# A change to a kernel

A Trainium2 kernel in raw Bass. Each change is traced through the code before it is run; then its result is given, and at the end why.

## The inputs

From the reference program:

~~~python
D_MODEL = 2048
BATCH = 1
SEQ = 256
DEPTH = 1
CHUNK = 64
NORM_EPS = 1e-6
RET_HEADS = 4
RET_DK = 256
RET_DV = 256
RET_QK = RET_HEADS * RET_DK
RET_WIDTH = RET_HEADS * RET_DV
ROPE_BASE = 10000.0
RWKV_HEAD = 64
RWKV_WIDTH = D_MODEL // 2
RWKV_HEADS = RWKV_WIDTH // RWKV_HEAD
DECAY_LORA = 64
AAA_LORA = 64
GATE_LORA = 128
RWKV_COLS = 3 * RWKV_WIDTH + DECAY_LORA + AAA_LORA + GATE_LORA
RWKV_GN_EPS = 64e-5
IN_COLS = 2 * RET_QK + 2 * RET_WIDTH + RWKV_COLS + 2 * D_MODEL
PEER_HEADS = 8
PEER_NKEYS = 128
PEER_NEXPERTS = PEER_NKEYS * PEER_NKEYS
PEER_DQ = 256
PEER_TOPK = 16
PEER_BLOCK = 128
kernel_name = 'hybrid_retention_rwkv7_peer_block'
_drawn_inputs = setup_inputs
def setup_inputs(seed: int = 0) -> dict:
    key = jax.random.key(seed)
    ks = jax.random.split(key, 32)
    f32 = jnp.float32
    L = DEPTH
    def nrm(k, shape, scale):
        return jax.random.normal(k, shape, f32) * scale
    return {
        'x': nrm(ks[0], (BATCH, SEQ, D_MODEL), 1.0),
        'norm1_w': 1.0 + nrm(ks[1], (L, D_MODEL), 0.02),
        'w_in': nrm(ks[2], (L, D_MODEL, IN_COLS), D_MODEL ** -0.5),
        'ret_gn_w': 1.0 + nrm(ks[3], (L, RET_WIDTH), 0.02),
        'ret_gn_b': nrm(ks[4], (L, RET_WIDTH), 0.02),
        'rwkv_mix': jax.random.uniform(ks[5], (L, RWKV_COLS), f32),
        'rwkv_w0': jax.random.uniform(ks[6], (L, RWKV_WIDTH), f32, -6.0, -1.0),
        'rwkv_w_up': nrm(ks[7], (L, DECAY_LORA, RWKV_WIDTH), 0.5 * DECAY_LORA ** -0.5),
        'rwkv_a0': nrm(ks[8], (L, RWKV_WIDTH), 0.1),
        'rwkv_a_up': nrm(ks[9], (L, AAA_LORA, RWKV_WIDTH), 0.5 * AAA_LORA ** -0.5),
        'rwkv_g_up': nrm(ks[10], (L, GATE_LORA, RWKV_WIDTH), GATE_LORA ** -0.5),
        'rwkv_k_k': 0.85 + nrm(ks[11], (L, RWKV_WIDTH), 0.02),
        'rwkv_k_a': 1.0 + nrm(ks[12], (L, RWKV_WIDTH), 0.02),
        'rwkv_r_k': nrm(ks[13], (L, RWKV_HEADS, RWKV_HEAD), 0.1),
        'rwkv_ln_w': 1.0 + nrm(ks[14], (L, RWKV_WIDTH), 0.02),
        'rwkv_ln_b': nrm(ks[15], (L, RWKV_WIDTH), 0.02),
        'w_ret_branch': nrm(ks[16], (L, RET_WIDTH, D_MODEL), RET_WIDTH ** -0.5),
        'w_rwkv_branch': nrm(ks[17], (L, RWKV_WIDTH, D_MODEL), RWKV_WIDTH ** -0.5),
        'w_out': nrm(ks[18], (L, D_MODEL, D_MODEL), D_MODEL ** -0.5),
        'norm2_w': 1.0 + nrm(ks[19], (L, D_MODEL), 0.02),
        'peer_w_q': nrm(ks[20], (L, D_MODEL, PEER_HEADS * PEER_DQ), D_MODEL ** -0.5),
        'peer_keys_1': nrm(ks[21], (L, PEER_NKEYS, PEER_DQ // 2), (PEER_DQ // 2) ** -0.5),
        'peer_keys_2': nrm(ks[22], (L, PEER_NKEYS, PEER_DQ // 2), (PEER_DQ // 2) ** -0.5),
        'peer_u': nrm(ks[23], (L, PEER_NEXPERTS, D_MODEL), D_MODEL ** -0.5),
        'peer_v': nrm(ks[24], (L, PEER_NEXPERTS, D_MODEL), 0.5),
        'final_norm_w': 1.0 + nrm(ks[25], (D_MODEL,), 0.02),
    }
def setup_inputs(seed=0):
    import zlib
    import numpy as np
    out = dict(_drawn_inputs(seed))
    spreads = {}
    factors = {'ret_gn_w': 23.422,
     'ret_gn_b': 23.303,
     'rwkv_w_up': 2.842,
     'rwkv_k_k': 39.667,
     'rwkv_k_a': 3.047,
     'rwkv_ln_w': 26.243,
     'rwkv_ln_b': 24.122,
     'final_norm_w': 20.214,
     'norm2_w': 7.912}
    for name, (base, spread) in spreads.items():
        noise = np.random.default_rng([zlib.crc32(name.encode()), seed]).standard_normal(out[name].shape)
        drawn = base * np.exp(spread * noise) if base else spread * noise
        out[name] = jnp.asarray(drawn.astype(out[name].dtype))
    for name, factor in factors.items():
        out[name] = (out[name] * factor).astype(out[name].dtype)
    return out
~~~

## The kernel

This version passes the check below. Parts that the changes do not touch are left out, as marked.

~~~python
import numpy as np
import concourse.bass as bass
from concourse import mybir
from contextlib import ExitStack
P = 128
TOK = 256
DM = 2048
KC = DM // P
HEADS = 4
NE = 16384
BLOCKS = NE // P
TOPK = 16
# ... lines 13 to 15 left out
NCONST = 2048
# ... lines 17 to 29 left out
U0, V0 = 276, 532
U_SPLIT = {"p_split": (0, 2), "d_split": (1, 3)}
V_SPLIT = {"p_split": (0, 2), "d_split": (1, 3)}
UPAIRS = BLOCKS // 2
# ... lines 34 to 41 left out
RK_AT, BLOCKS_MM, BLOCKS_OUT, V_AT = 40, (40, 43), (42, 45), 47
SPARSE = 32
DT = TOK - SPARSE
GATE_TURNS = DT // 8
FIRST_EXP_AT, EXP_AT, PICKED_AT, GATE_AT = 13, 28, 30, UPAIRS - 1 - GATE_TURNS
EARLY = 2 * GATE_AT
# ... lines 48 to 57 stand in the diff
    def link(self, ins):
        self.n += 1
        ins.then_inc(self.sem, 1)
        self.eng.wait_ge(self.sem, self.offset + self.n)
def run_loop(eng, first, count, body, peel=1):
    for i in range(first, first + peel):
        body(i)
    if first + peel < count:
        with eng.Fori(first + peel, count) as i:
            body(i)
def wait_past(eng, sem, value):
    if not (isinstance(value, int) and value <= 0):
        eng.wait_ge(sem, value)
def hybrid_block_kernel(nc, a):
    f32, f32r, u32 = mybir.dt.float32, mybir.dt.float32r, mybir.dt.uint32
    ALU, ACT, AX = mybir.AluOpType, mybir.ActivationFunctionType, mybir.AxisListType
    ds = bass.ds
    ctx = ExitStack()
    with ctx:
# ... lines 77 to 82 left out
        S = Sems()
        big = sb("big", [P, P, TOK])
        act_both = sb("act_both", [P, KC, 2, TOK], f32r)
        act_hi, act_lo = act_both[:, :, 0, :], act_both[:, :, 1, :]
        raw = sb("raw", [P, 4, 1024])
        w_hi = sb("w_hi", [P, 2, 1024], f32r)
        w_lo = sb("w_lo", [P, 2, 1024], f32r)
        cst = sb("cst", [P, NCONST])
# ... lines 91 to 95 left out
        PS = ctx.enter_context(nc.psum_tensor("PS", [P, 8, 512], f32))
        x1_dram = nc.dram_tensor("x1_scratch", [TOK, DM], f32, kind="Internal").ap()
        ident = cst[:, IDENT:IDENT + P]
# ... lines 99 to 106 left out
        def Z(lo, hi):
            return big[:, lo:hi, :]
        def flat(ap):
            return ap.rearrange("p c n -> p (c n)")
# ... lines 111 to 119 left out
        def per_token(name, lo=0, n=None):
# ... lines 121 to 136 left out
        part = small[:, 66:72].rearrange("p (t k) -> p t k", t=2)
# ... lines 138 to 145 left out
        L6, X, Xt = rows8(74), rows8(58), rows8(66)
# ... lines 147 to 175 left out
        def copy_block(q, off, part):
            dst = blk_off if off else blk_in
            at = 32 * ((q % 2) ^ off)
            return dst[32 * q:32 * q + 32, 16 * part:16 * part + 16], blocks_ps[32 * q:32 * q + 32, :, 1, at:at + 32]
# ... lines 180 to 183 left out
        eg = extra[:, 0:768].rearrange("p (w n) -> p w n", w=3)
        hotA = cst[:, S1MASK:S1MASK + 1024].rearrange("p (n e) -> p n e", n=8)
        hotB = [cst[:, S1MASK + 1024:S1MASK + 1536].rearrange("p (n e) -> p n e", n=4),
# ... lines 187 to 204 stand in the diff
            return ap[:, 1024 * w:1024 * w + 1024]
        block = ctx.enter_context(nc.Block())
        def seg_loop(eng, name, body, peel=1):
# ... lines 208 to 221 left out
        gated = [flat(Z(82 + 16 * tt, 98 + 16 * tt)) for tt in range(2)]
# ... lines 223 to 237 left out
        def split_done(stage, it, k, halves):
            of = U_SPLIT if stage == "u" else V_SPLIT
            name = "p_split" if k in of["p_split"] else "d_split"
            before = 0 if stage == "u" else UPAIRS * 2 * len(U_SPLIT[name])
            return S[name], it * (2 * len(of[name])) + (before + 2 * of[name].index(k) + halves)
# ... lines 243 to 245 left out
        def _(sp):
# ... lines 247 to 327 left out
            v_rows = a["peer_v"][0].rearrange("(b e) n -> b e n", e=P)
            sp.wait_ge(S["x2T_done"], 4)
            for q in range(4):
                sp.dma_start(xw[32 * q:32 * q + 32, :], flat(Z(106, 114))[0:SPARSE, :]).then_inc(S["xw_in"], 16)
            sp.dma_start(inv_high, a["norm2_w"][0].partition_broadcast(P)).then_inc(S["xw_in"], 16)
            def load_ids():
                sp.wait_ge(S["picked"], 1)
                sp.wait_ge(S["ids"], 1)
                for q in range(4):
                    cols = slice(32 * q, 32 * q + 32)
                    sp.dma_start(ids[cols, :], big[0:SPARSE, 104, cols].bitcast(u32)).then_inc(S["ids_in"], 16)
                    sp.dma_start(sgate[cols, :], big[0:SPARSE, 94, cols]).then_inc(S["ids_in"], 16)
            def load_u(it):
                for k in range(4):
                    if isinstance(it, int) and it == 0:
                        sp.wait_ge(S["unit_split"], 2 * (U0 + k) - 6)
                    else:
                        sp.wait_ge(*split_done("u", it - 1, k, 2))
                    sp.dma_start(raw[:, k, :], a["peer_u_t"][ds(it * 2 + k // 2, 1), k % 2]
                                 .rearrange("a p n -> p (a n)")).then_inc(S[f"raw_in{k}"], 16)
# ... lines 348 to 384 stand in the diff
                for h in range(2):
                    own = slice(64 * h, 64 * h + 64)
                    last = pe.matmul(out[own], w[own], x[own], start=start, stop=stop)
                return last
            def mm2(bank, wh, wl, kc, start, stop):
                if stop:
                    pe.matmul(PS[:, bank, 0:TOK], wl, act_hi[:, kc, :], start=False, stop=False)
# ... lines 392 to 395 left out
            def project(name, between=None):
                u0, g0, ng, ku, koff = SEG[name]
                def body(t, g, m, j):
# ... lines 399 to 401 left out
                    for kq in range(ku):
# ... lines 403 to 405 left out
                        for hh in range(2):
                            pe.wait_ge(S["unit_split"], m * 8 + 2 * slot + hh + 1)
                            for c in (2 * hh, 2 * hh + 1):
                                kc = koff + 4 * kq + c
                                for jj in range(2):
                                    cols = slice(c * 256 + jj * P, c * 256 + (jj + 1) * P)
                                    first, last_k = kq == 0 and c == 0, kq == ku - 1 and c == 3
                                    wh, wl = w_hi[:, slot % 2, cols], w_lo[:, slot % 2, cols]
                                    last = mm2(2 * par + jj, wh, wl, kc, first, last_k)
                            last.then_inc(S["half_used"], 1)
# ... lines 416 to 418 left out
            def token_unit(base, kq, ku, koff, bank, halves=(0, 1)):
                slot, m = kq % 4, base + kq // 4
                for hh in halves:
                    kc = koff + 2 * kq + hh
                    cols = slice(hh * 512, (hh + 1) * 512)
                    first, last_k = kq == 0 and hh == 0, kq == ku - 1 and hh == 1
# ... lines 425 to 477 left out
            def rwkv_between(unit):
# ... lines 479 to 500 left out
                if unit in BLOCKS_MM:
                    part = BLOCKS_MM.index(unit)
# ... lines 503 to 691 left out
            for tt in range(2):
                for q in range(4):
                    for c in range(4):
                        j = 4 * q + c
                        last = pe.matmul(PS[:, 4 * (1 - tt) + q, c * P:(c + 1) * P], big[:, 32 + j, tt * P:(tt + 1) * P],
# ... lines 697 to 714 stand in the diff
                wait_past(pe, S[f"gated{par}"], i)
                for t in range(4):
# ... lines 717 to 727 left out
            for w, src in enumerate((90, 92, 94)):
                for tt in range(2):
                    last = pe.transpose(PS[:, 6 + w // 2, (w % 2) * 256 + tt * P:(w % 2) * 256 + (tt + 1) * P],
                                        big[:, src + tt, 0:P], ident)
            last.then_inc(S["egT"], 1)
            with pe.Fori(PICKED_AT, GATE_AT) as it:
                u_blocks(it)
            pe.wait_ge(S["eg_done"], 2)
            u_blocks(GATE_AT, 0)
# ... lines 737 to 782 stand in the diff
                if hh == 0:
                    act.wait_ge(S[f"raw_in{slot}"], m * 16 + 16)
                if not first:
                    act.wait_ge(S["half_used"], m * 8 + (2 * slot - 3 + hh))
                act.activation(w_hi[:, slot % 2, hh * 512:(hh + 1) * 512], raw[:, slot, hh * 512:(hh + 1) * 512],
                               ACT.Copy).then_inc(S["unit_hi"], 1)
            def split_seg(name, evac=None, between=None, follow=None):
                u0, g0, ng, ku, _ = SEG[name]
                def body(t, g, m, j):
                    for kq in range(ku):
                        slot = unit_slot(ku, j, kq)
                        first = name == "main_rwkv" and isinstance(t, int) and t == 0 and j == 0 and kq < 2
# ... lines 795 to 801 left out
                        if kq == 1 and evac and not (isinstance(g, int) and g == 0):
                            act.wait_ge(S["half_used"], m * 8 + (4 * j if ku == 2 else 0))
# ... lines 804 to 809 left out
                if evac and name not in ("main_rwkv", "main_ret"):
                    act.wait_ge(S["half_used"], 2 * (u0 + ng * ku))
                    evac(ng - 1, (g0 + ng - 1) % 2)
            def split_tokens(name, evac=None, between=None, carried=None, ready=0):
                u0, g0, ng, ku, _ = SEG[name]
                def body(g, base, j):
                    for kq in range(ku):
                        for hh in range(0 if g == FIRST_GROUP[name] and kq < ready else 2):
                            hi(base + kq // 4, kq % 4, hh)
                        if kq == 1 and g == FIRST_GROUP[name]:
                            if carried:
                                act.wait_ge(S["half_used"], base * 8)
# ... lines 822 to 882 left out
            def rwkv_between(unit):
# ... lines 884 to 925 left out
                if unit in BLOCKS_OUT:
                    part = BLOCKS_OUT.index(unit)
# ... lines 928 to 1021 left out
            act.wait_ge(S["half_used"], 2 * SEG["wq"][0])
            square_new(3, 0)
            act.wait_ge(S["kT_done"], 1)
            act.activation(keysT, PS[:, 7, 0:256], ACT.Copy).then_inc(S["keysT"], 1)
            norm(xs, xn, 1)
            split_seg("wq")
            def u_hi(it, k):
                for hh in range(2):
                    hi(it + U0 // 4, k, hh)
            u_hi(0, 0)
            u_hi(0, 1)
            for tt in range(2):
                act.wait_ge(S["s_done"], tt + 1)
# ... lines 1035 to 1047 stand in the diff
                    row = hotA[:, 4 * par + t, :]
                    last = act.activation(row, row, ACT.Copy, scale=eg[:, 2, ds(i * 8 + (SPARSE + 4 * par + t), 1)])
                last.then_inc(S[f"hot{par}"], 1)
            def u_blocks(it):
                for k in range(4):
                    if not (isinstance(it, int) and it == 0 and k < 2):
# ... lines 1054 to 1079 left out
            with act.Fori(EXP_AT, GATE_AT) as it:
# ... lines 1081 to 1083 left out
            u_turn(1)
            with act.Fori(2, GATE_TURNS) as i:
                u_turn(i)
# ... lines 1087 to 1116 stand in the diff
                               accum_out=part_last[:, tt, q:q + 1]).then_inc(S["norm_sum"], 1)
# ... lines 1118 to 1128 stand in the diff
            root_last(1)
            for tt in range(2):
                act.wait_ge(S["norm_rstd"], 3 + tt)
                act.wait_ge(S["weighted"], tt + 1)
                y = flat(Z(24 + 8 * tt, 28 + 8 * tt))
                act.activation(y, y, ACT.Copy, scale=rstd[:, tt:tt + 1]).then_inc(S["normed"], 1)
        @block.gpsimd
        def _(pool):
# ... lines 1137 to 1162 left out
            for dst, src, done, n in ((X, XD, "x_in", 1), (Xt, XDt, "xt_in", 2)):
                pool.wait_ge(S["xd"], n)
                for q in range(4):
                    pool.tensor_copy(quadrant(dst, q), src[32 * q:32 * q + 32]).then_inc(S[done], 1)
                pool.wait_ge(S[done], 4)
            def low_parts(stage, it, of, m):
                for k in of["p_split"]:
                    for hh in range(2):
                        pool.wait_ge(S["unit_hi"], 8 * m + (2 * k + hh + 1))
                        cols = slice(hh * 512, (hh + 1) * 512)
                        pool.tensor_tensor(w_lo[:, k % 2, cols], raw[:, k, cols], w_hi[:, k % 2, cols].bitcast(f32),
                                           ALU.subtract).then_inc(S["p_split"], 1)
            def gather(t):
# ... lines 1176 to 1179 left out
                if t >= PICK_TILES:
                    pool.wait_ge(S["used"], 2 * PICK_TILES)
# ... lines 1182 to 1184 left out
            def add_sparse(q):
                if q == 0:
                    pool.wait_ge(S["used"], 4 * PICK_TILES)
                else:
                    pool.wait_ge(S["rows_added"], 16 * q)
                pool.dma_start(x1_dram[0:SPARSE, :], sparse_out[32 * q:32 * q + 32, :], accum_op=ALU.add).then_inc(S["rows_added"], 16)
            for g in range(2 * UPAIRS):
                for t in range(2 * PICK_TILES):
                    if USED_AT[t] - 2 == g:
# ... lines 1194 to 1200 stand in the diff
                pool.tensor_tensor(flat(Z(24 + 8 * tt, 28 + 8 * tt)), flat(Z(8 * tt, 8 * tt + 4)), flat(Z(16, 20)), ALU.mult).then_inc(S["weighted"], 1)
        @block.vector
        def _(dve):
            ch = Chain(dve, S["dve_chain"])
            link = ch.link
            def lo(m, slot, hh, done="unit_split"):
                dve.wait_ge(S["unit_hi"], m * 8 + 2 * slot + hh + 1)
                cols = slice(hh * 512, (hh + 1) * 512)
                dve.tensor_tensor(w_lo[:, slot % 2, cols], raw[:, slot, cols], w_hi[:, slot % 2, cols].bitcast(f32),
                                  ALU.subtract).then_inc(S[done], 1)
            def split_seg(name, evac=None, between=None):
                u0, g0, ng, ku, _ = SEG[name]
                def body(t, g, m, j):
                    for kq in range(ku):
# ... lines 1215 to 1222 left out
                        if kq == 1 and evac and not (isinstance(g, int) and g == 0):
                            dve.wait_ge(S["half_used"], m * 8 + (4 * j if ku == 2 else 0))
# ... lines 1225 to 1228 left out
                if evac and name not in ("main_rwkv", "main_ret"):
                    dve.wait_ge(S["half_used"], 2 * (u0 + ng * ku))
                    evac(ng - 1, (g0 + ng - 1) % 2)
            def split_tokens(name, evac=None, between=None, later=None, carried=None, carried_later=None, ready=0):
                u0, g0, ng, ku, _ = SEG[name]
                def body(g, base, j):
                    for kq in range(ku):
                        for hh in range(0 if g == FIRST_GROUP[name] and kq < ready else 2):
                            lo(base + kq // 4, kq % 4, hh)
                        if kq == 1 and g == FIRST_GROUP[name]:
                            if carried:
                                dve.wait_ge(S["half_used"], base * 8)
# ... lines 1241 to 1282 left out
            def evac_sum(base):
                def evac(g, par):
                    dst = big[:, base + 2 * g:base + 2 * g + 2, :] if isinstance(g, int) else big[:, ds(g * 2 + base, 2), :]
# ... lines 1286 to 1302 left out
            def mix(z, d, m, n, seen, done):
# ... lines 1304 to 1307 left out
                first = Z(z, z + n)[:, :, 0:1]
# ... lines 1309 to 1420 left out
            shift, decay, late, inverse = shift_steps(), decay_steps(), late_steps(), inverse_steps()
# ... lines 1422 to 1424 left out
            def rwkv_between(unit):
# ... lines 1426 to 1437 left out
                if unit in BLOCKS_OUT:
                    part = BLOCKS_OUT.index(unit)
# ... lines 1440 to 1572 left out
            def evac_ret(g, par):
                if g == 0:
                    dve.wait_ge(S["proj_evac"], SEG["ret"][1])
                for tt in range(2):
                    cols = gated[tt][:, g * 512:(g + 1) * 512]
                    last = dve.tensor_tensor(cols, PS[:, 2 * par + tt, :], cols, ALU.mult)
                last.then_inc(S["proj_evac"], 1)
            def evac_rwkv(g, par):
                for tt in range(2):
                    cols = gated[tt][:, 2048 + g * 512:2048 + (g + 1) * 512]
# ... lines 1583 to 1596 left out
            def evac_out(g, par):
                if g == 0:
                    dve.wait_ge(S["x_again"], 16)
                for tt in range(2):
                    x1 = flat(Z(90 + 8 * tt, 98 + 8 * tt))[:, g * 512:(g + 1) * 512]
# ... lines 1602 to 1635 left out
            def pick_steps():
# ... lines 1637 to 1639 left out
                for tt in range(2):
# ... lines 1641 to 1677 left out
                    dve.tensor_tensor(top, top, sums[:, 8 * tt:8 * tt + 8].unsqueeze(2).broadcast_to([P, 8, 16]),
                                      ALU.subtract).then_inc(S["topm"], 1)
# ... lines 1680 to 1686 left out
            def u_lo(it, k):
                for hh in range(2):
                    lo(it + U0 // 4, k, hh, "d_split")
            def gate_in(i, par):
                g = G[:, :, 8 * i + 4 * par:8 * i + 4 * par + 4]
# ... lines 1692 to 1700 stand in the diff
                wait_past(dve, S[f"g_mm{par}"], i)
                dve.tensor_tensor(hotB[par], bc(iota_ps, 4), bc(eg[:, 1, ds(i * 8 + (SPARSE + 4 * par), 4)], P, 2), ALU.is_equal)
            def hot_e1(i, par):
                dve.tensor_tensor(hotA[:, 4 * par:4 * par + 4, :], bc(iota_ps, 4), bc(eg[:, 0, ds(i * 8 + (SPARSE + 4 * par), 4)], P, 2),
                                  ALU.is_equal).then_inc(S[f"hot{par}"], 1)
            def sparse_step(g, w):
                if g not in USED_AT:
                    return
                t = USED_AT.index(g)
                j, half = t % PICK_TILES, slice(1024 * w, 1024 * w + 1024)
                if w == 0:
                    dve.wait_ge(S[f"landed{t % LANDS}"], 16 * (t // LANDS + 1))
                if t < PICK_TILES:
                    row = land_u[t % LANDS][:, half]
                    dve.tensor_tensor_reduce(row, row, xw[:, half], 1.0, 0.0, ALU.mult, ALU.add, dots[:, w, j:j + 1]).then_inc(S["used"], 1)
                    return
                row = land_v[t % LANDS][:, half]
                if j == 0:
                    dve.tensor_scalar(sparse_out[:, half], row, dots[:, 1, j:j + 1], None, ALU.mult).then_inc(S["used"], 1)
                else:
                    dve.wait_ge(S["used"], 2 * t + w - 1)
                    dve.scalar_tensor_tensor(sparse_out[:, half], row, dots[:, 1, j:j + 1], sparse_out[:, half], ALU.mult, ALU.add).then_inc(S["used"], 1)
# ... lines 1723 to 1728 stand in the diff
                        hot_e2(i, par)
                        hot_e1(i, par)
                    if not first:
                        late_in(i - 1, par)
                    for k in U_SPLIT["d_split"]:
                        if k // 2 == par:
                            u_lo(i + GATE_AT, k)
                    sparse_step(i + GATE_AT, par)
            def u_step(unit):
                it, k = unit // 4, unit % 4
                if k in U_SPLIT["d_split"]:
# ... lines 1740 to 1745 stand in the diff
                link(dve.tensor_tensor(xw[:, half], xw[:, half], inv_high[:, half], ALU.mult))
            def expert_ids():
                dve.wait_ge(S["picked"], 1)
                dve.scalar_tensor_tensor(big[0:SPARSE, 104, 0:P].bitcast(u32), big[0:SPARSE, 90, 0:P], float(P), big[0:SPARSE, 92, 0:P],
                                         ALU.mult, ALU.add).then_inc(S["ids"], 1)
# ... lines 1751 to 1771 left out
            turns = 4 * (GATE_AT - PICKED_AT - 1)
            for n in range(turns):
                u_step(4 * PICKED_AT + 4 + n)
                at, end = (EARLY + (BLOCKS - EARLY) * m // turns for m in (n, n + 1))
# ... lines 1776 to 1816 stand in the diff
                dve.tensor_scalar(ss[:, tt:tt + 1], ss[:, tt:tt + 1], 1.0 / DM, NORM_EPS, ALU.mult, ALU.add).then_inc(S["norm_mean"], 1)
            def finish(tt):
                dve.wait_ge(S["norm_root"], 3 + tt)
                dve.reciprocal(rstd[:, tt:tt + 1], rstd[:, tt:tt + 1]).then_inc(S["norm_rstd"], 1)
# ... lines 1821 to 1835 stand in the diff
def shape_constants():
    c = np.zeros((P, NCONST), np.float32)
# ... lines 1838 to 1881 left out
~~~

## The check

Each version is built for the chip and then run in the instruction-level simulator with its race detector on. The run must end, and the outputs must be finite and agree with the reference within bounds. A version can fail by a data race, a semaphore race, a deadlock, NaN or inf, wrong values, a read of memory that it has not written, or a refusal by the build. The simulator fills memory that was never written with NaN and refuses most reads of bytes that still belong to an earlier tile.

## Change 1, to the kernel above

~~~diff
--- before.py
+++ after.py
@@ -48,10 +48,10 @@
 PICK_TILES = TOPK * 8 * SPARSE // P
 DOT_AT = [18 + 2 * t for t in range(6)] + list(range(29, GATE_AT))
 DOT_AT += [GATE_AT + 27 * t // (PICK_TILES - len(DOT_AT)) for t in range(PICK_TILES - len(DOT_AT))]
-MAC_AT = [66 + 8 * t // 5 for t in range(PICK_TILES)]
+MAC_AT = [66 + 8 * t // 5 for t in range(17)] + [100 + 5 * t // 4 for t in range(PICK_TILES - 17)]
 USED_AT = DOT_AT + MAC_AT
 LANDS = 3
-IDS_AT, ADD_AT, FINAL_AT = 15, 118, 54
+IDS_AT, ADD_AT, FINAL_AT = 15, 119, 24
 class Chain:
     def __init__(self, eng, sem):
         self.eng, self.sem, self.n, self.offset = eng, sem, 0, 0
@@ -187,18 +187,20 @@
                 onehot2[:, :].rearrange("p (n e) -> p n e", n=4)]
         late_out = [cst[:, SIN:SIN + DT], extra[:, 768:768 + DT]]
         G = big.rearrange("p a b -> p (a b)")[:, 0:BLOCKS * DT].rearrange("p (e n) -> p e n", n=DT)
-        act2 = act_both.rearrange("p c w n -> p (c w n)")[:, 0:4 * DT].rearrange("p (s w n) -> p s w n", s=2, w=2)
+        act2 = act_both.rearrange("p c w n -> p (c w n)")[:, 0:8 * DT].rearrange("p (s w n) -> p s w n", s=4, w=2)
         xw, inv_high = flat(inv[:, 0:2, :]), flat(inv[:, 2:4, :])
         tails = [flat(Z(112, 120)), flat(Z(120, 128))]
         land_u, land_v, sparse_out = [inv_high, *tails], [inv_high, tails[0], xw], tails[1]
         ids, sgate = vec[:, 0:32].bitcast(u32), vec[:, 32:64]
         dots = vec[:, 64:128].rearrange("p (w j) -> p w j", w=2)
-        out_T = Z(64, 80)
+        out_T = [cst[:, 256:256 + 8 * DT].rearrange("p (c n) -> p c n", c=8), flat(Z(64, 72))[:, 0:8 * DT].rearrange("p (c n) -> p c n", c=8)]
+        odd_tiles = xw[:, 0:8 * DT].rearrange("p (c w n) -> p c w n", c=4, w=2)
         part_last = small[:, 34:42].rearrange("p (t k) -> p t k", t=2)
-        def v_bank(j):
-            return PS[:, j // 2, (j % 2) * DT:(j % 2 + 1) * DT]
-        def v_both(bank):
-            return PS[:, bank, 0:2 * DT].rearrange("p (t n) -> p t n", t=2)
+        rows_of = [(SPARSE, SPARSE + P), (SPARSE + P, TOK)]
+        def pair_bank(bank):
+            return PS[:, bank, 0:2 * DT].rearrange("p (w n) -> p w n", w=2)
+        def summed(bank):
+            return PS[:, bank, 0:2 * DT].rearrange("p (w n) -> p n w", w=2)
         def rowof(at):
             return G[:, at, :] if isinstance(at, int) else G[:, ds(at, 1), :].rearrange("p a n -> p (a n)")
         def cols_of(ap, w):
@@ -348,37 +350,44 @@
             run_loop(sp, 0, IDS_AT, load_u)
             load_ids()
             run_loop(sp, IDS_AT, UPAIRS - IDS_AT + IDS_AT, load_u, 0)
-            def load_v(it):
+            def load_v(h, it):
                 for k in range(4):
-                    if isinstance(it, int) and it == 0:
+                    if h == 0 and isinstance(it, int) and it == 0:
                         sp.wait_ge(*split_done("u", UPAIRS - 1, k, 2))
                     else:
-                        sp.wait_ge(*split_done("v", it - 1, k, 2))
-                    sp.dma_start(raw[:, k, :], v_rows[ds(it * 2 + k // 2, 1), :, (k % 2) * 1024:(k % 2 + 1) * 1024]
+                        sp.wait_ge(*split_done("v", it + (h * (BLOCKS // 4) - 1), k, 2))
+                    sp.dma_start(raw[:, k, :], v_rows[ds(it * 4 + k, 1), :, h * 1024:(h + 1) * 1024]
                                  .rearrange("a e n -> e (a n)")).then_inc(S[f"raw_in{k}"], 16)
-            run_loop(sp, 0, FINAL_AT, load_v)
-            sp.wait_ge(S["half_used"], 2 * (V0 + 2 * 28))
+            run_loop(sp, 0, BLOCKS // 4, lambda it: load_v(0, it))
+            run_loop(sp, 0, FINAL_AT, lambda it: load_v(1, it))
+            sp.wait_ge(S["half_used"], 2 * (V0 + BLOCKS + 28))
             for piece in range(12):
                 if piece == 8:
                     sp.wait_ge(S["rows_added"], 16 * 4)
                 if piece % 2 == 0:
-                    load_v(FINAL_AT + piece // 2)
+                    load_v(1, FINAL_AT + piece // 2)
                 part, q = piece // 4, piece % 4
+                cols = slice(q * 512, (q + 1) * 512)
                 if part == 0:
-                    sp.dma_start(flat(Z(16 + 2 * q, 18 + 2 * q)),
-                                 a["final_norm_w"][q * 512:(q + 1) * 512].partition_broadcast(P)).then_inc(S["fw_in"], 16)
+                    sp.dma_start(flat(Z(16 + 2 * q, 18 + 2 * q)), a["final_norm_w"][cols].partition_broadcast(P)).then_inc(S["fw_in"], 16)
                 else:
-                    tt = 2 - part
-                    sp.dma_start(flat(Z(8 * tt + 2 * q, 8 * tt + 2 * q + 2)),
-                                 x1_dram[tt * P:(tt + 1) * P, q * 512:(q + 1) * 512]).then_inc(S["x1_in"], 16)
-            for it in range(FINAL_AT + 6, BLOCKS // 2):
-                load_v(it)
+                    x1 = flat(Z(8 * (part - 1) + 2 * q, 8 * (part - 1) + 2 * q + 2))
+                    lo_, hi_ = rows_of[part - 1]
+                    sp.dma_start(x1[0:hi_ - lo_, :], x1_dram[lo_:hi_, cols]).then_inc(S["x1_in"], 16)
+                    if part == 2:
+                        sp.dma_start(x1[hi_ - lo_:P, :], x1_dram[0:SPARSE, cols]).then_inc(S["x1_in"], 16)
+            for it in range(FINAL_AT + 6, BLOCKS // 4):
+                load_v(1, it)
             for tt in range(2):
                 for h in (1, 0):
                     sp.wait_ge(*((S["normed"], 3 + tt) if h == 0 else (S["y_ready"], tt + 1)))
                     cols = slice(1024 * h, 1024 * h + 1024)
-                    sp.dma_start(a["out"][0, tt * P:(tt + 1) * P, cols], flat(Z(24 + 8 * tt, 32 + 8 * tt))[:, cols]).then_inc(S["stored"], 16)
-            sp.wait_ge(S["stored"], 64)
+                    y = flat(Z(24 + 8 * tt, 32 + 8 * tt))
+                    lo_, hi_ = rows_of[tt]
+                    sp.dma_start(a["out"][0, lo_:hi_, cols], y[0:hi_ - lo_, cols]).then_inc(S["stored"], 16)
+                    if tt == 1:
+                        sp.dma_start(a["out"][0, 0:SPARSE, cols], y[hi_ - lo_:P, cols]).then_inc(S["stored"], 16)
+            sp.wait_ge(S["stored"], 96)
         @block.tensor
         def _(pe):
             def per_head(out, w, x, start=True, stop=True):
@@ -697,18 +706,17 @@
                                          keysT[:, (j % 2) * P:(j % 2 + 1) * P], start=True, stop=True)
                 last.then_inc(S["s_done"], 1)
             def um(it, k):
-                out = PS[:, 4 + k // 2, 0:DT]
+                bank = 4 + k // 2
                 for hh in range(2):
                     if k % 2 == 0 and hh == 0:
-                        wait_past(pe, S[f"gelu{k // 2}"], it)
+                        wait_past(pe, S[f"gelu{k // 2}"], 2 * it - 1)
                     pe.wait_ge(S["unit_hi"], it * 8 + (2 * U0 + 2 * k + hh + 1))
                     chunks = [((k % 2) * 8 + 4 * hh + c, slice((4 * hh + c) * P, (4 * hh + c + 1) * P)) for c in range(4)]
                     for kc, cols in chunks:
-                        pe.matmul(out, w_hi[:, k % 2, cols], act_hi[:, kc, SPARSE:TOK], start=kc == 0, stop=False)
-                        pe.matmul(out, w_hi[:, k % 2, cols], act_lo[:, kc, SPARSE:TOK], start=False, stop=False)
+                        pe.matmul(pair_bank(bank), w_hi[:, k % 2, cols], act_both[:, kc, :, SPARSE:TOK], start=kc == 0, stop=False)
                     pe.wait_ge(*split_done("u", it, k, hh + 1))
                     for kc, cols in chunks:
-                        last = pe.matmul(out, w_lo[:, k % 2, cols], act_hi[:, kc, SPARSE:TOK], start=False, stop=kc == 15)
+                        last = pe.matmul(PS[:, bank, 0:DT], w_lo[:, k % 2, cols], act_hi[:, kc, SPARSE:TOK], start=False, stop=kc == 15)
                     last.then_inc(S["half_used"], 1)
             def gates_mm(i, par):
                 pe.wait_ge(S[f"hot{par}"], 2 * i + 2)
@@ -737,46 +745,68 @@
             with pe.Fori(1, GATE_TURNS) as i:
                 u_blocks(i + GATE_AT, i)
             u_blocks(BLOCKS // 2 - 1, GATE_TURNS)
-            def vm(it, k, first=False, final=False):
-                b = k // 2
-                if k % 2 == 0:
-                    pe.wait_ge(S["act2_split"], it * 2 + (b + 1))
+            def bank_free(h, j):
+                if h == 1:
+                    pe.wait_ge(S["out_odd" if j % 2 else "out_even"], j // 2 + 1)
+                elif j == 0:
+                    pe.wait_ge(S["hot1"], 2 * GATE_TURNS)
+                elif j in (4, 5):
+                    pe.wait_ge(S[f"gelu{j - 4}"], 2 * UPAIRS)
+                elif j in (6, 7):
+                    pe.wait_ge(S[f"gated{j - 6}"], GATE_TURNS)
+            def vm(h, it, k, first=False):
+                pe.wait_ge(S["act2_split"], it * 4 + (h * BLOCKS + k + 1))
                 for hh in range(2):
-                    tiles = [(8 * (k % 2) + 4 * hh + t, slice((4 * hh + t) * P, (4 * hh + t + 1) * P)) for t in range(4)]
-                    pe.wait_ge(S["unit_hi"], it * 8 + (2 * V0 + 2 * k + hh + 1))
+                    tiles = [(4 * hh + t, slice((4 * hh + t) * P, (4 * hh + t + 1) * P)) for t in range(4)]
+                    pe.wait_ge(S["unit_hi"], it * 8 + (2 * (V0 + h * BLOCKS) + 2 * k + hh + 1))
                     for j, cols in tiles:
-                        if first and j == 0:
-                            pe.wait_ge(S["hot1"], 2 * GATE_TURNS)
-                        if first and j in (8, 10):
-                            pe.wait_ge(S[f"gelu{(j - 8) // 2}"], UPAIRS)
-                        if first and j in (12, 14):
-                            pe.wait_ge(S[f"gated{(j - 12) // 2}"], GATE_TURNS)
-                        for w in range(2):
-                            pe.matmul(v_bank(j), w_hi[:, k % 2, cols], act2[:, b, w, :], start=first and j % 2 == 0 and w == 0, stop=False)
-                    pe.wait_ge(*split_done("v", it, k, hh + 1))
+                        if first:
+                            bank_free(h, j)
+                        pe.matmul(pair_bank(j), w_hi[:, k % 2, cols], act2[:, k], start=first, stop=False)
+                    pe.wait_ge(*split_done("v", it + h * (BLOCKS // 4), k, hh + 1))
                     for j, cols in tiles:
-                        last = pe.matmul(v_bank(j), w_lo[:, k % 2, cols], act2[:, b, 0, :], start=False, stop=final and j % 2 == 1)
-                        if final and j % 2:
-                            last.then_inc(S["tile_done"], 1)
-                    if not final:
-                        last.then_inc(S["half_used"], 1)
-                    elif 2 * (k % 2) + hh > 0:
-                        turn_rows(2 * (k % 2) + hh - 1)
+                        last = pe.matmul(PS[:, j, 0:DT], w_lo[:, k % 2, cols], act2[:, k, 0, :], start=False, stop=False)
+                    last.then_inc(S["half_used"], 1)
             def turn_rows(q):
-                pe.wait_ge(S["out_even"], q + 1)
-                pe.wait_ge(S["out_odd"], q + 1)
-                for tt in range(2):
+                bank, of = 2 * q, out_T[q // 2]
+                if q < 2:
+                    pe.wait_ge(S["out_even"], 4 + 2 * q + 2)
+                    pe.wait_ge(S["odd_sum"], 4)
+                else:
+                    pe.wait_ge(S["out_even"], 4 + (6 if q == 2 else 8))
+                for tt, (lo_, hi_) in enumerate(rows_of):
                     for c in range(4):
-                        last = pe.transpose(PS[:, 2 * q + tt, c * P:(c + 1) * P], out_T[:, 4 * q + c, tt * P:(tt + 1) * P], ident)
+                        last = pe.transpose(PS[0:hi_ - lo_, bank + tt, c * P:(c + 1) * P], of[:, 4 * (q % 2) + c, lo_ - SPARSE:hi_ - SPARSE], ident)
                     last.then_inc(S["rows_T"], 1)
-            def v_pair(it, first=False, final=False):
-                for k in range(4):
-                    vm(it, k, first and k < 2, final and k >= 2)
-            v_pair(0, first=True)
-            with pe.Fori(1, BLOCKS // 2 - 1) as it:
-                v_pair(it)
-            v_pair(BLOCKS // 2 - 1, final=True)
-            turn_rows(3)
+            def last_units(h):
+                it = BLOCKS // 4 - 1
+                for j in range(8):
+                    cols, halves = slice(j * P, (j + 1) * P), j // 4 + 1
+                    for k in (2, 3):
+                        if j == 0:
+                            pe.wait_ge(S["act2_split"], h * BLOCKS + 4 * it + k + 1)
+                        if j % 4 == 0:
+                            pe.wait_ge(S["unit_hi"], 2 * (V0 + h * BLOCKS + 4 * it + k) + halves)
+                        pe.matmul(pair_bank(j), w_hi[:, k % 2, cols], act2[:, k], start=False, stop=False)
+                    for k in (2, 3):
+                        if j % 4 == 0:
+                            pe.wait_ge(*split_done("v", it + h * (BLOCKS // 4), k, halves))
+                        last = pe.matmul(PS[:, j, 0:DT], w_lo[:, k % 2, cols], act2[:, k, 0, :], start=False, stop=k == 3)
+                    last.then_inc(S["tile_done"], 1)
+                    if h == 1 and j in (2, 4, 6):
+                        turn_rows((j - 2) // 2)
+                if h == 1:
+                    turn_rows(3)
+            for h in range(2):
+                def v_blocks(it, first=False, final=False):
+                    for k in range(2 if final else 4):
+                        vm(h, it, k, first and k == 0)
+                    if final:
+                        last_units(h)
+                v_blocks(0, first=True)
+                with pe.Fori(1, BLOCKS // 4 - 1) as it:
+                    v_blocks(it)
+                v_blocks(BLOCKS // 4 - 1, final=True)
         @block.scalar
         def _(act):
             def hi(m, slot, hh, first=False):
@@ -1035,13 +1065,12 @@
                 act.activation(flat(Z(74 + 8 * tt, 82 + 8 * tt)).rearrange("p (q n) -> p q n", q=4), PS[:, 4 - 4 * tt:8 - 4 * tt, :],
                                ACT.Copy).then_inc(S["sc_copied"], 1)
             def gelu(it, b):
-                act.wait_ge(S["half_used"], it * 8 + (2 * U0 + 4 * b + 4))
-                act.activation(rowof(2 * it + b if isinstance(it, int) else it * 2 + b), PS[:, 4 + b, 0:DT], ACT.Gelu).then_inc(S[f"gelu{b}"], 1)
+                act.wait_ge(S[f"gelu{b}"], 2 * it + 1)
+                dst = rowof(2 * it + b if isinstance(it, int) else it * 2 + b)
+                act.activation(dst, dst, ACT.Gelu).then_inc(S[f"gelu{b}"], 1)
             def late_gelu(i, b):
-                act.wait_ge(S["half_used"], i * 8 + (2 * U0 + 8 * GATE_AT + 4 * b + 4))
-                if not (isinstance(i, int) and i == 0):
-                    act.wait_ge(S["late"], i * 2 + (b - 1))
-                act.activation(late_out[b], PS[:, 4 + b, 0:DT], ACT.Gelu).then_inc(S[f"gelu{b}"], 1)
+                act.wait_ge(S[f"gelu{b}"], 2 * i + (2 * GATE_AT + 1))
+                act.activation(late_out[b], late_out[b], ACT.Gelu).then_inc(S[f"gelu{b}"], 1)
             def hot_gate(i, par):
                 act.wait_ge(S[f"hot{par}"], 2 * i + 1)
                 for t in range(4):
@@ -1087,30 +1116,42 @@
             u_turn(GATE_TURNS)
             act.wait_ge(S["gated0"], GATE_TURNS)
             act.wait_ge(S["gated1"], GATE_TURNS)
-            def v_hi(it):
+            def odd_out(j):
+                act.wait_ge(S["tile_done"], j + 1)
+                act.activation(odd_tiles[:, j // 2], pair_bank(j), ACT.Copy).then_inc(S["out_odd"], 1)
+            def v_hi(h, it):
                 for k in range(4):
-                    b = k // 2
-                    if k % 2 == 0:
-                        if isinstance(it, int) and it == 0 and b == 0:
-                            act.wait_ge(S["half_used"], 2 * V0 - 2)
+                    u = it * 4 + (V0 + h * BLOCKS + k)
+                    start = isinstance(it, int) and it == 0
+                    if start and h == 0:
+                        act.wait_ge(S["half_used"], 2 * V0 - 2)
+                    elif start and h == 1 and k >= 2:
+                        act.wait_ge(S["tile_done"], 8)
+                    else:
+                        act.wait_ge(S["half_used"], u * 2 - 6)
+                    act.activation(act2[:, k, 0, :], rowof(4 * it + k if isinstance(it, int) else it * 4 + k), ACT.Copy).then_inc(S["act2_hi"], 1)
+                    for hh in range(2):
+                        if start and h == 1 and k < 2:
+                            if k == 0:
+                                odd_out(4 * hh + 1)
+                                if hh == 0:
+                                    odd_out(3)
+                            act.wait_ge(S["tile_done"], 4 * hh + 4)
+                            hi(it + (V0 + h * BLOCKS) // 4, k, hh, True)
                         else:
-                            act.wait_ge(S["half_used"], it * 8 + 2 * (V0 + 2 * b - 2))
-                        act.activation(act2[:, b, 0, :], rowof(2 * it + b if isinstance(it, int) else it * 2 + b), ACT.Copy).then_inc(S["act2_hi"], 1)
-                    for hh in range(2):
-                        hi(it + V0 // 4, k, hh)
-                    if isinstance(it, int) and it == 0 and k == 0:
+                            hi(it + (V0 + h * BLOCKS) // 4, k, hh)
+                    if start and h == 0 and k == 0:
                         late_gelu(GATE_TURNS, 1)
-                    if isinstance(it, int) and it == 0 and k == 1:
                         act.wait_ge(S["topm"], 3)
                         act.activation(dots[:, 0, :], dots[:, 0, :], ACT.Gelu).then_inc(S["gexp"], 1)
                         sqrt_table()
-            run_loop(act, 0, EARLY // 2, v_hi)
+                    if start and h == 1 and k == 0:
+                        odd_out(7)
+            run_loop(act, 0, EARLY // 4, lambda it: v_hi(0, it))
             act.wait_ge(S["late"], BLOCKS - EARLY)
-            with act.Fori(EARLY // 2, BLOCKS // 2) as it:
-                v_hi(it)
-            def odd_out(bank):
-                act.wait_ge(S["tile_done"], bank + 1)
-                act.activation(out_T[:, 2 * bank:2 * bank + 2, SPARSE:TOK], v_both(bank), ACT.Copy).then_inc(S["out_odd"], 1)
+            with act.Fori(EARLY // 4, BLOCKS // 4) as it:
+                v_hi(0, it)
+            run_loop(act, 0, BLOCKS // 4, lambda it: v_hi(1, it))
             def square_last(tt, q):
                 act.wait_ge(S["res_done"], 1 + 2 * q + tt)
                 act.activation(flat(Z(40 + 4 * q + 2 * tt, 42 + 4 * q + 2 * tt)), flat(Z(8 * tt + 2 * q, 8 * tt + 2 * q + 2)), ACT.Square,
@@ -1118,11 +1159,9 @@
             def root_last(tt):
                 act.wait_ge(S["norm_mean"], 3 + tt)
                 act.activation(rstd[:, tt:tt + 1], ss[:, tt:tt + 1], ACT.Sqrt).then_inc(S["norm_root"], 1)
-            for q in range(4):
-                odd_out(2 * q + 1)
-                if q > 0:
-                    square_last(0, q - 1)
-                    square_last(1, q - 1)
+            for q in range(3):
+                square_last(0, q)
+                square_last(1, q)
             square_last(0, 3)
             root_last(0)
             square_last(1, 3)
@@ -1194,7 +1233,13 @@
                         gather(t)
                 if ADD_AT <= g < ADD_AT + 4:
                     add_sparse(g - ADD_AT)
+                if g == 97:
+                    for j in (1, 3, 5, 7):
+                        pool.wait_ge(S["out_odd"], j // 2 + 1)
+                        pool.tensor_tensor(out_T[0][:, j, :], odd_tiles[:, j // 2, 0, :], odd_tiles[:, j // 2, 1, :], ALU.add).then_inc(S["odd_sum"], 1)
                 low_parts("u" if g < UPAIRS else "v", g % UPAIRS, U_SPLIT if g < UPAIRS else V_SPLIT, U0 // 4 + g)
+                if g == 97:
+                    pool.wait_ge(S["odd_sum"], 4)
             pool.wait_ge(S["fw_in"], 64)
             for tt in range(2):
                 pool.wait_ge(S["res_done"], 3 + tt)
@@ -1692,9 +1737,12 @@
                 dve.wait_ge(S[f"g_mm{par}"], i + 1)
                 wait_past(dve, S["late"], 2 * i + par)
                 dve.tensor_tensor(g, PS[:, 6 + par, :].rearrange("p (t e) -> p e t", t=4), g, ALU.mult).then_inc(S[f"gated{par}"], 1)
+            def usum(it, b, late=True):
+                dve.wait_ge(S["half_used"], it * 8 + (2 * U0 + 4 * b + 4))
+                dve.tensor_reduce(late_out[b] if late else G[:, 2 * it + b, :], summed(4 + b), AX.X, ALU.add).then_inc(S[f"gelu{b}"], 1)
             def late_in(i, b):
                 rows = rowof(2 * i + (EARLY + b))
-                dve.wait_ge(S[f"gelu{b}"], i + (GATE_AT + 1))
+                dve.wait_ge(S[f"gelu{b}"], 2 * i + (2 * GATE_AT + 2))
                 dve.wait_ge(S[f"gated{b}"], i + 1 if isinstance(i, int) and i < GATE_TURNS or not isinstance(i, int) else GATE_TURNS)
                 dve.tensor_tensor(rows, rows, late_out[b], ALU.mult).then_inc(S["late"], 1)
             def hot_e2(i, par):
@@ -1723,6 +1771,7 @@
             def gate_turn(i):
                 first, final = (isinstance(i, int) and i == at for at in (0, GATE_TURNS))
                 for par in range(2):
+                    usum(i + (GATE_AT - 1), par, not first)
                     if not first:
                         gate_in(i - 1, par)
                     if not final:
@@ -1740,6 +1789,8 @@
                     u_lo(it, k)
                 if k % 2:
                     sparse_step(it, k // 2)
+                if unit >= 4 and k % 2 == 0:
+                    usum(it - 1, k // 2, False)
             def scale_rows(w):
                 half = slice(1024 * w, 1024 * w + 1024)
                 dve.wait_ge(S["xw_in"], 16 * 5)
@@ -1776,41 +1827,50 @@
                 last = dve.memset(G[:, at:end, :], 1.0)
             link(last)
             gate_turn(0)
-            dve.wait_ge(S["gelu0"], GATE_AT)
-            dve.wait_ge(S["gelu1"], GATE_AT)
+            dve.wait_ge(S["gelu0"], 2 * GATE_AT)
+            dve.wait_ge(S["gelu1"], 2 * GATE_AT)
             gate_turn(1)
             for i in range(2, GATE_TURNS + 1):
                 gate_turn(i)
-            late_in(GATE_TURNS, 0)
-            def v_lo(it):
-                g = UPAIRS + it
-                for b in range(2):
-                    dve.wait_ge(S["act2_hi"], it * 2 + b + 1)
-                    dve.tensor_tensor(act2[:, b, 1, :], rowof(2 * it + b), act2[:, b, 0, :].bitcast(f32), ALU.subtract).then_inc(S["act2_split"], 1)
-                    for k in V_SPLIT["d_split"]:
-                        if k // 2 == b:
-                            for hh in range(2):
-                                lo(it + V0 // 4, k, hh, "d_split")
-                    if it == 0 and b == 0:
-                        late_in(GATE_TURNS, 1)
+            usum(BLOCKS // 2 - 1, 0)
+            def sum_tile(h, j):
+                dve.wait_ge(S["tile_done"], 8 * h + j + 1)
+                dve.tensor_reduce(out_T[h][:, j, :], summed(j), AX.X, ALU.add).then_inc(S["out_even"], 1)
+            def v_lo(h, it):
+                g = UPAIRS + h * (BLOCKS // 4) + it
+                for k in range(4):
+                    if g == 96 and k == 0:
+                        sum_tile(0, 0)
+                        sum_tile(0, 2)
+                    dve.wait_ge(S["act2_hi"], it * 4 + (h * BLOCKS + k + 1))
+                    dve.tensor_tensor(act2[:, k, 1, :], rowof(4 * it + k), act2[:, k, 0, :].bitcast(f32), ALU.subtract).then_inc(S["act2_split"], 1)
+                    if g == 96 and k == 0:
+                        sum_tile(0, 4)
+                        sum_tile(0, 6)
+                    if k in V_SPLIT["d_split"]:
+                        for hh in range(2):
+                            lo(it + (V0 + h * BLOCKS) // 4, k, hh, "d_split")
+                    if g == UPAIRS and k == 0:
+                        usum(BLOCKS // 2 - 1, 1)
+                        late_in(GATE_TURNS, 0)
                         dve.wait_ge(S["used"], 2 * PICK_TILES)
                         dve.tensor_tensor(dots[:, 0, :], dots[:, 0, :], dots[:, 1, :], ALU.add).then_inc(S["topm"], 1)
-                    if it == 0 and b == 1:
+                    if g == UPAIRS and k == 1:
+                        late_in(GATE_TURNS, 1)
+                    if g == UPAIRS and k == 3:
                         dve.wait_ge(S["gexp"], 3)
                         link(dve.tensor_tensor(dots[:, 1, :], dots[:, 0, :], sgate, ALU.mult))
-                    sparse_step(g, b)
-                    if it == BLOCKS // 2 - 4 and b == 0:
-                        dve.memset(out_T[:, :, 0:SPARSE], 0.0)
+                    if k % 2:
+                        sparse_step(g, k // 2)
             dve.wait_ge(*split_done("u", UPAIRS - 1, 3, 2))
-            for it in range(BLOCKS // 2):
-                v_lo(it)
-            def even_out(bank):
-                dve.wait_ge(S["tile_done"], bank + 1)
-                dve.tensor_copy(out_T[:, 2 * bank:2 * bank + 2, SPARSE:TOK], v_both(bank)).then_inc(S["out_even"], 1)
+            for h in range(2):
+                for it in range(BLOCKS // 4):
+                    v_lo(h, it)
             def add_last(tt, q):
                 dve.wait_ge(S["rows_T"], 1 + 2 * q + tt)
-                x1 = flat(Z(8 * tt + 2 * q, 8 * tt + 2 * q + 2))
-                dve.tensor_tensor(x1, x1, PS[:, 2 * q + tt, :], ALU.add).then_inc(S["res_done"], 1)
+                n = rows_of[tt][1] - rows_of[tt][0]
+                x1 = flat(Z(8 * tt + 2 * q, 8 * tt + 2 * q + 2))[0:n, :]
+                dve.tensor_tensor(x1, x1, PS[0:n, 2 * q + tt, :], ALU.add).then_inc(S["res_done"], 1)
             def mean_last(tt):
                 dve.wait_ge(S["norm_sum"], 15 + tt)
                 link(dve.tensor_reduce(ss[:, tt:tt + 1], part_last[:, tt, :], AX.X, ALU.add))
@@ -1821,15 +1881,16 @@
                 dve.wait_ge(S["norm_rstd"], 3 + tt)
                 dve.scalar_tensor_tensor(flat(Z(28 + 8 * tt, 32 + 8 * tt)), flat(Z(8 * tt + 4, 8 * tt + 8)), rstd[:, tt:tt + 1],
                                          flat(Z(20, 24)), ALU.mult, ALU.mult).then_inc(S["y_ready"], 1)
-            dve.wait_ge(S["x1_in"], 128)
+            dve.wait_ge(S["x1_in"], 192)
             dve.wait_ge(S["fw_in"], 64)
-            for q in range(4):
-                even_out(2 * q)
-                if q > 0:
-                    add_last(0, q - 1)
-                    add_last(1, q - 1)
-            add_last(0, 3)
-            add_last(1, 3)
+            for j in range(8):
+                sum_tile(1, j)
+                if j in (4, 6):
+                    for tt in range(2):
+                        add_last(tt, (j - 4) // 2)
+            for q in (2, 3):
+                for tt in range(2):
+                    add_last(tt, q)
             for tt in range(2):
                 mean_last(tt)
                 finish(tt)
~~~

### Trace

1. The diff, hunk by hunk.
 - Constants: MAC_AT is split (17 tiles at 66+8t//5, then 15 at 100+5t//4), ADD_AT=119, FINAL_AT=24.
 - Views: act2 has 4 slots; out_T becomes a cst half and Z(64,72); odd_tiles lies over xw; pair_bank and summed cover 448 columns of a bank.
 - SP: load_v takes (h, it); x1 and out rows are rotated by SPARSE; x1_in reaches 192 and stored 96.
 - PE: um writes a pair bank; vm, bank_free, turn_rows and last_units are new (half_used, tile_done, act2_split).
 - ACT: gelu and late_gelu work in place on gelu0/gelu1; v_hi takes (h, it); odd_out moves inside it.
 - Pool: at g=97 it sums odd_tiles (odd_sum).
 - DVE: usum, sum_tile and v_lo are new or rewritten; add_last uses partial partitions.

2. Sizes. DT=256-32=224, GATE_TURNS=28, GATE_AT=35, EARLY=70, PICK_TILES=32. A pair bank is 448 fp32 = 1792 bytes, inside a 2 KiB bank and under 512 columns. act2 is 4·2·224=1792 elements, that is kc 0 to 3. out_T[0] is cst 256..2048, which ends exactly at NCONST. odd_tiles takes 1792 of xw's 2048 columns. All fit.

3. um and usum. Does the second half of a pair bank accumulate properly? `start=kc == 0` sits on the matmul that covers both w halves, so the first write clears and fills both. The w_lo products then add to half 0 only, and `summed` adds the halves. The Trainium skill's PSUM page says that first_mm clears the bank's bits and that last_mm has no effect, so on the chip the missing stop on half 1 does no harm. VectorE may read PSUM, with one PSUM input here.

4. Counts on gelu0. Two engines increment it: usum on DVE and gelu on ACT. um(it) waits for 2it-1. With u usums and g gelus, g≤u, so 2it-1 needs u≥it, meaning usum(it-1) is done. gelu(it) waits for 2it+1 with g≤it, so u≥it+1. late_in(i) waits for 2i+72, that is 2·pair+2; usum for the next pair is later in DVE order, so g must include that pair's gelu. bank_free asks 2·64=128, the exact total. The counts decide what they should. Where ACT calls gelu inside u_blocks and u_turn is left out, so its order against u_lo is not judged.

5. Landing buffers. Are odd_tiles overwritten by a gather into xw? xw is land_v[2], used by t%3==2. MAC tile 15 (t=47) is consumed at g=90; the next one, tile 18 (t=50), is at 101 and is gathered at g=99. Pool waits for odd_sum≥4 at g=97. odd_out waits for tile_done, which needs act2_split of g=95, issued on DVE after g=90. Ordered on both sides. Row reuse: SP waits for 28 rows of h=1, and 28·224=6272 covers Z(0,24)=6144.

6. Sparse rows. used totals 128 after g=117, and add_sparse(0) at g=119 asks 4·32=128. The rows_added wait at piece 8 precedes load_v(1,28), g=124, while Pool needs only loads up to g=122 to issue add_sparse(3). No cycle here.

7. half_used at the V stage. The base is exact: DVE's usum expects it·8+2U0+4b+4, and um gives 2 per unit, so all of U ends at 2·532=1064. `vm` ends each half with `last.then_inc(S["half_used"], 1)`, 2 per unit. In `v_blocks(BLOCKS // 4 - 1, final=True)`, `for k in range(2 if final else 4)` runs vm for k=0 and 1 only, and units 2 and 3 go to `last_units(h)`. That function ends each tile with `last.then_inc(S["tile_done"], 1)` and never increments half_used. Does h=0 therefore leave half_used short?

8. Counting: h=0 runs 128 units, of which 126 go through vm. half_used ends at 1064+252=1316, not 2·(532+128)=1320. No other printed instruction adds the missing 4, and bank_free, turn_rows, odd_out and sum_tile increment other semaphores.

9. First trip of h=1 on ACT. V0+BLOCKS=660, so m=660//4=165. For k=0 and k=1, `hi(it + (V0 + h * BLOCKS) // 4, k, hh, True)` skips the half_used wait and uses tile_done instead; tile_done reaches 8 from PE's last_units(0). PE then runs vm(1,0,0) and vm(1,0,1), after sum_tile(0,·) on DVE and odd_out on ACT free the banks: out_even needs DVE's four sums (0, 2, 4, 6) and out_odd needs ACT's odd_out for 1, 3, 5, 7, all issued by k=0. half_used rises to 1318, then 1320.

10. k=2 on ACT. act2 waits for `S["tile_done"], 8`, which is met. Then `hi(165, 2, 0)` is called with first=False. It runs `act.wait_ge(S["half_used"], m * 8 + (2 * slot - 3 + hh))` = 1320+4-3+0 = 1321. Only units 0 and 1 of h=1 can be finished, which leaves 1320. The next half_used increment is vm(1,0,2) on PE, and it first waits on unit_hi for unit 662: 2·660+2·2+0+1=1325. That value comes only from the very hi call that is stuck. ACT waits for PE and PE waits for ACT.

11. Could another engine release it? Pool and DVE only wait on unit_hi for slot 2 or 3 of this block. SP has queued loads of the next block behind their split counts. None of them increments half_used. An intermediate count of 1321 cannot arise, since PE is in program order and vm(1,0,2) is next. The same shortfall shows in `act.wait_ge(S["half_used"], u * 2 - 6)` for later trips, but those are not reached.

12. Could the base hold four extra increments? ACT's `2 * V0 - 2` and hi's reuse waits would then pass two units early through all of U, and usum would read unfinished banks. The exact base stands.

13. Weighing. The PSUM layout, landing buffers, row rotation and gelu counts hold in the printed lines; the hidden gelu call order is an open point that would at worst also stop the run. The half_used shortfall of 4 is certain on every schedule and stops ACT and PE at the third unit of the second column half, before any output is stored. The forecast is a hang.

Verdict before the run: it deadlocks (chance of passing: 4 in 100).

### Result

The version deadlocked.

~~~text
DeadlockException: Deadlock detected!
simulate(): machine quiescent with 62 timeline(s) still parked — deadlock:
  core 0 I-10854: parked on SemWait { wait: SyncWait { sync_type: semaphore, id: 201, ant_name: Some("s_unit_hi"), wait_mode: sem_ge_imm, wait_value: Some(1325), wait_reg: None }, receive_overhead_ns: 35 }
  core 0 I-15344: parked on SemWait { wait: SyncWait { sync_type: semaphore, id: 240, ant_name: Some("s_act2_hi"), wait_mode: sem_ge_imm, wait_value: Some(132), wait_reg: None }, receive_overhead_ns: 7 }
[cut]
~~~

## Trying a fix

Steps 8 and 10 found it. PE or Pool waits for unit_hi 1325 and DVE for act2_hi 132; both values come from ACT, held at half_used 1321. The repair must supply the four missing increments in `last_units`, keeping every half_used wait as written.

~~~diff
--- before.py
+++ after.py
@@ -793,4 +793,6 @@
                             pe.wait_ge(*split_done("v", it + h * (BLOCKS // 4), k, halves))
                         last = pe.matmul(PS[:, j, 0:DT], w_lo[:, k % 2, cols], act2[:, k, 0, :], start=False, stop=k == 3)
+                        if k == 2 and j >= 4:
+                            last.then_inc(S["half_used"], 1)
                     last.then_inc(S["tile_done"], 1)
                     if h == 1 and j in (2, 4, 6):
~~~

Tiles 4 to 7 add four, so half_used reaches 1320 before h=1 and 1321 means its first half. Counts 1319 and 1320 come slightly early, but no printed wait asks for 1317 to 1320; the restart uses tile_done. In h=1 the last wait is 1572, below the added counts. The SP wait of 1376 becomes exact. The unexercised output tail and left-out gelu calls could still hide a race. Chance of passing: 84 in 100.

The patched version passed the check.

The pass confirms that four more `half_used` increments end the hang. The patch cures the fault and gives up nothing of the change; the patched version was not run on a chip. "Counts 1319 and 1320 come slightly early" leaves out 1318: in unit order it stands for unit 2's second half, which ends with tile 7, and the patch gives it at tile 5. No printed wait asks for it.

## Why change 1 failed

The rule comes from the code: every `half_used` target counts two increments per unit. Before the change the last `vm` calls also gave `tile_done` in place of `half_used`, but no `hi` followed them; now the whole second half of V does, with absolute targets. By the code a chip would hang too, since no instruction that can still run supplies the count ACT waits for.

The trace in hindsight. Steps 8 to 10 decided it, and their counts hold.

Step 11 is false in "Pool and DVE only wait on unit_hi": by the message and `v_lo`, DVE's k=3 waits for `act2_hi`. Step 6 is false in "loads up to g=122": `add_sparse(3)` precedes `low_parts` at g=122, so loads up to g=121 suffice. Step 8 is false in listing `bank_free` among the functions that increment other semaphores: it only waits. The count of 1316 does not depend on it. Step 1 is false in calling `vm` and `turn_rows` new: both stood in the code before the change, which rewrites them.

Step 4 left the order inside the omitted `u_turn` and `u_blocks` open. The patched version differs from the failing one only in the `half_used` increments and passes, which settles that doubt and the PSUM, landing and row checks for the simulator only.

To carry over. When the last units of a loop move into a special routine with its own semaphore, recount the old semaphore across the boundary and test it against every later absolute wait that still uses it. The first ones may still be met: here the waits for 1314 and 1316 at k=0 and k=1 passed, and only the wait for 1321 did not.
